# A change to a kernel

A Trainium2 kernel in raw Bass. Each change is traced through the code before it is run; then its result is given, and at the end why.

## The inputs

From the reference program:

~~~python
D_MODEL = 1024
BATCH = 1
SEQ = 1024
DEPTH = 1
N_MEM = 256
D_MIX = D_MODEL
CHUNK = 128
GM_GROUPS = 4
GM_WIDTH = D_MIX // 2
GM_DIM = GM_WIDTH // GM_GROUPS
SB_WIDTH = D_MIX - GM_WIDTH
SB_HEADS = 8
SB_HEAD_DIM = SB_WIDTH // SB_HEADS
Q_BLOCK = 128
IN_COLS = 2 * GM_WIDTH + 3 * SB_WIDTH
X_HEADS = 4
X_HEAD_DIM = D_MODEL // X_HEADS
D_FF = 4 * D_MODEL
EPS = 1e-6
kernel_name = "hybrid_gmlp_stickbreaking_memxattn_block"
_drawn_inputs = setup_inputs
def setup_inputs(seed: int = 0) -> dict:
    key = jax.random.key(seed)
    ks = jax.random.split(key, 20)
    f32 = jnp.float32
    def nrm(k, shape, scale):
        return jax.random.normal(k, shape, f32) * scale
    def gain(k, shape):
        return 1.0 + 0.02 * jax.random.normal(k, shape, f32)
    L = DEPTH
    return {
        "x": jax.random.normal(ks[0], (BATCH, SEQ, D_MODEL), f32),
        "mem": jax.random.normal(ks[1], (BATCH, N_MEM, D_MODEL), f32),
        "norm_mix_g": gain(ks[2], (L, D_MODEL)),
        "w_in": nrm(ks[3], (L, D_MODEL, IN_COLS), D_MODEL ** -0.5),
        "gm_v_norm_g": gain(ks[4], (L, GM_WIDTH)),
        "w_spatial": nrm(ks[5], (L, GM_GROUPS, CHUNK, CHUNK), 0.5 * CHUNK ** -0.5),
        "b_spatial": 1.0 + 0.01 * jax.random.normal(ks[6], (L, GM_GROUPS, CHUNK), f32),
        "head_norm_g": gain(ks[7], (L, D_MIX)),
        "w_out": nrm(ks[8], (L, D_MIX, D_MODEL), D_MIX ** -0.5),
        "norm_cross_g": gain(ks[9], (L, D_MODEL)),
        "norm_mem_g": gain(ks[10], (L, D_MODEL)),
        "w_cq": nrm(ks[11], (L, D_MODEL, D_MODEL), D_MODEL ** -0.5),
        "w_ckv": nrm(ks[12], (L, D_MODEL, 2 * D_MODEL), D_MODEL ** -0.5),
        "w_co": nrm(ks[13], (L, D_MODEL, D_MODEL), D_MODEL ** -0.5),
        "norm_ffn_g": gain(ks[14], (L, D_MODEL)),
        "w_ff1": nrm(ks[15], (L, D_MODEL, D_FF), D_MODEL ** -0.5),
        "w_ff2": nrm(ks[16], (L, D_FF, D_MODEL), D_FF ** -0.5),
        "norm_final_g": gain(ks[17], (D_MODEL,)),
    }
def setup_inputs(seed=0):
    import zlib
    import numpy as np
    out = dict(_drawn_inputs(seed))
    spreads = {}
    factors = {'norm_mix_g': 3.179,
     'gm_v_norm_g': 8.0,
     'b_spatial': 8.0,
     'head_norm_g': 3.79,
     'norm_cross_g': 8.0,
     'norm_mem_g': 8.0,
     'norm_ffn_g': 3.796,
     'norm_final_g': 2.864}
    for name, (base, spread) in spreads.items():
        noise = np.random.default_rng([zlib.crc32(name.encode()), seed]).standard_normal(out[name].shape)
        drawn = base * np.exp(spread * noise) if base else spread * noise
        out[name] = __import__('jax').numpy.asarray(drawn.astype(out[name].dtype))
    for name, factor in factors.items():
        out[name] = (out[name] * factor).astype(out[name].dtype)
    return out
~~~

## The kernel

This version passes the check below. Parts that the changes do not touch are left out, as marked.

~~~python
import concourse.bass as bass
from concourse import mybir
from concourse.alu_op_type import AluOpType as ALU
import numpy as np
F32 = mybir.dt.float32
F32R = mybir.dt.float32r
ACT = mybir.ActivationFunctionType
AX = mybir.AxisListType
P = 128
D = 1024
SEQ = 1024
TB = SEQ // P
KC = D // P
HALF = 512
GROUPS = 4
HEADS = 8
HD = 64
PAIRS = HEADS // 2
# ... lines 19 to 29 left out
N_V = 0
N_QK = N_V + 8
N_GV = N_QK + 4 * PAIRS
N_U = N_GV + 8
N_OUT = N_U + 8
N_CQ = N_OUT + 16
N_CK = N_CQ + 16
N_CV = N_CK + 16
N_CO = N_CV + 16
N_FF = N_CO + 16
# ... lines 40 to 46 stand in the diff
    def counted(m):
        if N_QK <= m < N_GV or N_CQ <= m < N_CV or m >= N_FF:
            return m % 2 == 0
        return m % 8 < 7
    return sum(counted(m) for m in range(n + 1))
# ... lines 52 to 57 stand in the diff
    base = (nc.sbuf_base + 31) // 32 * 32
    A0 = base
    B0 = A0 + 64 * KB
    H0 = B0 + 64 * KB
    WS0 = H0 + 32 * KB
    RAW0 = WS0 + 32 * KB
    MISC0 = RAW0 + 8 * KB
    misc_at = [MISC0]
    def at(name, shape, dtype, offset):
        return nc.alloc_sbuf_tensor_at(name, shape, dtype, offset=offset)
    def misc(name, shape, dtype=F32):
        t = at(name, shape, dtype, misc_at[0])
        misc_at[0] += (4 * int(np.prod(shape[1:])) + 31) // 32 * 32
        return t
    AT_ = at("actA", [P, 2, KC, SEQ], F32R, A0)
    BT_ = at("actB", [P, 2, KC, SEQ], F32R, B0)
    XSA = at("stageA", [P, KC, SEQ], F32, A0 + 32 * KB)
# ... lines 75 to 80 stand in the diff
    M_W = [896, 1024]
    BE_W = [640, 768, 896, 1024]
    MBUF = at("one_minus_beta", [P, sum(M_W)], F32, B0 + 48 * KB)
    NEGM = at("causal_neg", [P, P], F32, B0 + 48 * KB + 4 * sum(M_W))
    A_T_EVEN = misc_at[0]
    ATR = [misc("a_T_even", [P, 2, 7 * P], F32R), at("a_T_odd", [P, 2, SEQ], F32R, B0 + 56 * KB)]
# ... lines 87 to 98 stand in the diff
    MEMT = BT_[:, :, :, 0:N_MEM]
    K2T = BT_[:, :, :, N_MEM:2 * N_MEM]
    BF = at("actB_f32", [P, 2, KC, SEQ], F32, B0)
    def v2_at(part, mb, c):
        return BT_[:, part, 2 * mb + c, HALF:SEQ]
    def pt_at(v, part, mb):
        return BT_[:, part, 4 + 2 * (v % 2) + mb, HALF:SEQ]
    HID = at("hid_T", [P, 2, 4, SEQ], F32R, A0)
# ... lines 107 to 113 left out
    CG = misc("gains", [P, 5, KC])
# ... lines 115 to 118 left out
    G_MIX, G_HEAD, G_CROSS, G_MEM, G_FFN = range(5)
    PS = nc.alloc_psum_tensor("ps", [P, 8, HALF], F32)
    def f32(ap):
        return ap.bitcast(F32)
    S = {}
    def sem(name):
        S[name] = nc.alloc_semaphore(name)
        return S[name]
    raw_in = [sem(f"raw_in{i}") for i in range(RAW_SLOTS)]
    w_hi = sem("w_hi")
    w_lo_pool = sem("w_lo_pool")
    w_lo_dve = sem("w_lo_dve")
    w_used = sem("w_used")
    const_in = sem("const_in")
    const_made = sem("const_made")
    x_in = [sem(f"x_in{t}") for t in range(TB)]
    class Norm:
        def __init__(self, name):
            self.squared = sem(name + "_squared")
            self.mean = sem(name + "_mean")
            self.rstd = sem(name + "_rstd")
            self.scaled = sem(name + "_scaled")
            self.turned = sem(name + "_turned")
            self.hi = sem(name + "_hi")
            self.lo = sem(name + "_lo")
    n_x, n_h1, n_mem, n_h2, n_fin = (Norm(n) for n in ("x", "h1", "mem", "h2", "fin"))
    v_done, v_hi, v_lo = sem("v_done"), sem("v_hi"), sem("v_lo")
    proj_done, qk_hi, qk_lo, qk_now = sem("proj_done"), sem("qk_hi"), sem("qk_lo"), sem("qk_now_ready")
    z_done, z_masked, sig, scanned, a_done = sem("z_done"), sem("z_masked"), sem("sig"), sem("scanned"), sem("a_done")
# ... lines 148 to 154 stand in the diff
    a_squared, a_summed, a_mean, a_rstd, a_scaled = (sem("a_" + n) for n in ("squared", "summed", "mean", "rstd", "scaled"))
    mt_turned, mt_hi, mt_lo = sem("mt_turned"), sem("mt_hi"), sem("mt_lo")
    x2_in = [sem(f"x_again{t}") for t in range(TB)]
    wout_done, wout_added = sem("wout_done"), sem("wout_added")
    q2_done, q2_hi, q2_lo = sem("q2_done"), sem("q2_hi"), sem("q2_lo")
    mem_in = sem("mem_in")
    k2_done, k2_hi, k2_lo = sem("k2_done"), sem("k2_hi"), sem("k2_lo")
    v2_done, v2_hi, v2_lo = sem("v2_done"), sem("v2_hi"), sem("v2_lo")
    xs_done, xs_max, xs_neg, xs_exp, xs_inv, xs_prob = (sem("xs_" + n) for n in ("done", "max", "neg", "exp", "inv", "prob"))
    xt_done, xt_hi, xt_lo, xo_done, xo_hi, xo_lo = (sem(n) for n in ("xt_done", "xt_hi", "xt_lo", "xo_done", "xo_hi", "xo_lo"))
    down_done, down_added = sem("down_done"), sem("down_added")
    ff1_done, ff_relu, ff_sq, hid_hi, hid_lo = (sem(n) for n in ("ff1_done", "ff_relu", "ff_sq", "hid_hi", "hid_lo"))
    gf_in, y_made, y_out = sem("gf_in"), sem("y_made"), sem("y_out")
    def wait_lo(eng, n, more=0):
        eng.wait_ge(w_lo_dve if lo_on_vector(n) else w_lo_pool, lo_count(n) + more)
    def tok(tb, n=1):
        return slice(tb * P, (tb + n) * P)
    def xs(stage, tb):
        return stage[:, :, tok(tb)]
    def split_hi(out, src, gain=None):
        if gain is None:
            return nc.scalar.activation(out, src, ACT.Copy)
        return nc.scalar.activation(out, src, ACT.Copy, scale=gain)
    def split_lo(out, src, hi, gain=None):
        if gain is None:
            return nc.vector.tensor_tensor(out, src, f32(hi), ALU.subtract)
        return nc.vector.scalar_tensor_tensor(out, src, gain, f32(hi), ALU.mult, ALU.subtract)
    def freed(n):
        if n < N_QK:
            return (w_used, used_count(n)) if n < 7 else (v_done, TB)
        if n < N_GV:
            pair, j = divmod(n - N_QK, 4)
            return (w_used, used_count(n)) if j % 2 == 0 else (proj_done, 4 * pair + j + 1)
        for first, done in ((N_GV, gv_done), (N_U, u_done), (N_OUT, wout_done), (N_OUT + 8, wout_done), (N_CO, down_done), (N_CO + 8, down_done)):
# ... lines 189 to 200 left out
        return (w_used, used_count(n)) if kh == 0 else (ff1_done, 4 + f + 1)
    def place_free(n):
        if n < WS_SLOTS:
            return None
        if n < N_QK + 4:
            return freed(n - 8)
# ... lines 207 to 224 stand in the diff
    def unit_of(w, kh, c):
        return w.rearrange("(k p) n -> p k n", p=P)[:, 4 * kh:4 * kh + 4, bass.ds(c, P)]
    block = nc.Block()
    with block:
        @block.sync
        def _(sp):
            def load(n, src, more=0, unit=False):
# ... lines 232 to 236 left out
                sp.dma_start(dst, src).then_inc(raw_in[n % 4], 16)
# ... lines 238 to 278 left out
        def _(pool):
# ... lines 280 to 287 left out
            def row_rstd(norm, tb, width=D, src=SS, dst=RS):
# ... lines 289 to 291 left out
                pool.tensor_tensor(dst[:, tb:tb + 1], dst[:, tb:tb + 1], NEGH[:, 0:1], ALU.pow).then_inc(norm.rstd, 1)
# ... lines 293 to 299 left out
            for j in range(4):
                weight_lo(pool, N_QK + j)
            def weigh(u, s):
                tb = s % TB
                w = (tb + 1) * P
# ... lines 305 to 323 stand in the diff
            def group_rstd(which, tb, n, width, summed, mean, rstd):
                pool.wait_ge(summed, tb + 1)
                s, r = ST[:, 0, which, tb, 0:n], ST[:, 1, which, tb, 0:n]
# ... lines 327 to 335 stand in the diff
                if tb == TB - 1:
                    for n in range(N_CQ, N_CQ + 2):
                        weight_lo(pool, n)
                row_rstd(n_h1, tb)
            for n in range(N_CQ + 2, N_CQ + 8):
                weight_lo(pool, n)
# ... lines 342 to 372 left out
        def _(act):
# ... lines 374 to 380 left out
            def evac_turned(norm, tb, dst, gain, count0=0):
                for b in range(2):
                    act.wait_ge(norm.turned, 2 * tb + b + 1)
                    for k in range(4 * b, 4 * b + 4):
                        last = split_hi(dst[:, 0, k, tok(tb)], PS[:, 2 + b, tok(k % 4)], CG[:, gain, k:k + 1])
# ... lines 386 to 407 left out
            for j in range(4):
                weight_hi(act, N_QK + j)
            evac_v(TB - 1)
            def evac_proj(j, i4, dst, bank):
                act.wait_ge(proj_done, i4 + j + 1)
# ... lines 413 to 418 stand in the diff
                    n = min(4, tb + 1 - 4 * g) * P
                    count = groups_before(s) + g + 1 + g24
                    act.wait_ge(t_done, count)
                    if g == 0 and not (isinstance(u, int) and u < 2):
                        act.wait_ge(pv_done, u - 1)
                    split_hi(ATR[tb % 2][:, 0, g * HALF:g * HALF + n], PS[:, 4 + g, 0:n]).then_inc(at_hi, 1)
            def sigmoids(u, s):
                tb = s % TB
                w = (tb + 1) * P
                z0 = 2 * (s % 2)
                m0, b0 = sum(M_W[:s % 2]), sum(BE_W[:s % 4])
                zp = PS[:, z0:z0 + 2, :].rearrange("p b n -> p (b n)")[:, 0:w]
                act.wait_ge(z_masked, u + 1)
                nc.scalar.activation(BEBUF[:, b0:b0 + w], zp, ACT.Sigmoid, scale=Z_SCALE).then_inc(sig, 1)
                if not (isinstance(u, int) and u < 2):
                    act.wait_ge(a_done, u - 1)
                nc.scalar.activation(MBUF[:, m0:m0 + w], zp, ACT.Sigmoid, scale=-Z_SCALE).then_inc(sig, 1)
            act.wait_ge(v_lo, TB)
            for u in range(4):
# ... lines 438 to 508 stand in the diff
            def evac_merged(i, tb, half):
                act.wait_ge(mt_turned, i + 1)
                for k in range(4):
                    last = split_hi(AT_[:, 0, 4 * half + k, tok(tb)], PS[:, 2 + i % 2, tok(k)],
                                    CG[:, G_HEAD, 4 * half + k:4 * half + k + 1])
# ... lines 514 to 528 stand in the diff
                square_a(tb)
            gelu_u(5)
            evac_merged(4, 4, 1)
            evac_merged(5, 0, 0)
            gelu_u(6)
# ... lines 534 to 692 left out
        def _(dve):
# ... lines 694 to 716 left out
            def lo_proj(j, i4, dst, bank):
                dve.wait_ge(qk_hi, i4 + j + 1)
                half = slice((j % 2) * HALF, (j % 2 + 1) * HALF)
                split_lo(dst[:, j // 2, 1, half], PS[:, bank, :], dst[:, j // 2, 0, half]).then_inc(qk_lo, 1)
            def take_qk(i, half):
                dve.wait_ge(z_done, 16 * i)
                dve.wait_ge(qk_lo, 4 * i + 4)
                t = slice(half * HALF, (half + 1) * HALF)
                nc.vector.tensor_copy(QKC[:, :, :, t], QKN[:, :, :, t]).then_inc(qk_now, 1)
            for j in range(4):
                lo_proj(j, 0, QKC, 4 + j)
            def scan(u, s):
                w = (s % TB + 1) * P
                m0 = sum(M_W[:s % 2])
                dve.wait_ge(sig, 2 * u + 2)
                m = MBUF[:, m0:m0 + w][:, ::-1]
                nc.vector.tensor_tensor_scan(m, m, m, 1.0, ALU.mult, ALU.bypass).then_inc(scanned, 1)
            def sum_o(u, s, head):
                dve.wait_ge(pv_done, u + 1)
                nc.vector.tensor_reduce(O[:, s % TB, bass.ds(head * HD, HD)], PS[:, 6, 0:2 * HD].rearrange("p (a d) -> p d a", a=2),
                                        AX.X, ALU.add).then_inc(o_done, 1)
            def lo_a(s, g24):
                tb = s % TB
                for g in range(1 if tb < 4 else 2):
                    n = min(4, tb + 1 - 4 * g) * P
                    dve.wait_ge(at_hi, groups_before(s) + g + 1 + g24)
                    keys = slice(g * HALF, g * HALF + n)
                    split_lo(ATR[tb % 2][:, 1, keys], PS[:, 4 + g, 0:n], ATR[tb % 2][:, 0, keys]).then_inc(at_lo, 1)
            def mask(u, s):
                tb = s % TB
                b, c = 2 * (s % 2) + tb // 4, (tb % 4) * P
                dve.wait_ge(z_done, u + 1)
                nc.vector.tensor_tensor(PS[:, b, c:c + P], PS[:, b, c:c + P], NEGM[:, :], ALU.add).then_inc(z_masked, 1)
            dve.wait_ge(const_made, 5)
            for u in range(5):
                if u >= 4:
                    lo_a(u - 4, 0)
# ... lines 754 to 807 stand in the diff
                    c = 4 * half + k
                    last = split_lo(AT_[:, 1, c, tok(tb)], PS[:, 2 + i % 2, tok(k)], AT_[:, 0, c, tok(tb)], CG[:, G_HEAD, c:c + 1])
                last.then_inc(mt_lo, 1)
            def gate(half, g):
                dve.wait_ge(mix_done, 4 * half + g + 1)
                dve.wait_ge(u_gelu, 4 * half + 4)
                u = U[:, 4 * half:4 * half + 4, tok(g)]
                nc.vector.scalar_tensor_tensor(u, PS[:, 4 + g, :].rearrange("p (c d) -> p c d", c=4), BSP[:, g:g + 1], u,
                                               ALU.add, ALU.mult).then_inc(gated, 1)
            def finish_a(half):
                for tb in range(4 * half, 4 * half + 4):
                    group_sum(a_squared, 2, tb, GROUPS, a_summed)
                    if tb > 4 * half:
# ... lines 821 to 827 stand in the diff
            lo_merged(4, 4, 1)
            lo_merged(5, 0, 0)
            lo_merged(6, 5, 1)
            lo_merged(7, 1, 0)
# ... lines 832 to 974 left out
        def _(pe):
            mm = nc.tensor.matmul
            def three(out, w_hi_, w_lo_, m_hi, m_lo, first, last, between=iter(())):
                mm(out, w_hi_, m_hi, start=first, stop=False)
                next(between, None)
                mm(out, w_hi_, m_lo, start=False, stop=False)
                next(between, None)
                return mm(out, w_lo_, m_hi, start=False, stop=last)
            def turn(chunk, bank, ks):
                for q, k in enumerate(ks):
                    last = nc.tensor.transpose(PS[:, bank, tok(q)], chunk(k), ident[:, :])
                return last
# ... lines 987 to 992 left out
            def token_major(src, tb, bank, n0, done, last_block):
                for k in range(KC):
                    if tb == 0:
                        wait_lo(pe, n0 + k)
                    last = three(PS[:, bank, :], src[:, 0, k, tok(tb)], src[:, 1, k, tok(tb)], WS[:, k, 0, :], WS[:, k, 1, :],
                                 k == 0, k == KC - 1)
                    if last_block and k < KC - 1:
                        last.then_inc(w_used, 1)
                last.then_inc(done, 1)
            def feature_major(src, bank, place, n0, more, cols, done, first_half, last_half):
                for k in range(KC):
# ... lines 1004 to 1007 left out
                    last = three(PS[:, bank, 0:width], w[:, 0, :], w[:, 1, :], src[:, 0, k, cols], src[:, 1, k, cols], k == 0, k == KC - 1)
                    if last_half and k == 3:
                        last.then_inc(w_used, 1)
                last.then_inc(done, 1)
# ... lines 1012 to 1015 left out
            for tb in range(TB):
                pe.wait_ge(n_x.lo, 2 * tb + 2)
                if tb >= 2:
                    pe.wait_ge(v_lo, tb - 1)
# ... lines 1020 to 1027 stand in the diff
                    if j % 2 == 0 and k % 4 == 0:
                        wait_lo(pe, N_QK + place, 4 * pair)
                    w = WS[:, place, :, tok(k % 4)]
                    last = three(PS[:, bank, :], w[:, 0, :], w[:, 1, :], AT_[:, 0, k, halves[j % 2]], AT_[:, 1, k, halves[j % 2]],
                                 k == 0, k == KC - 1, between)
                    if j % 2 == 1 and k == 3:
                        last.then_inc(w_used, 1)
# ... lines 1035 to 1046 stand in the diff
                rows = slice(HD * hh, HD * hh + HD)
                w = (tb + 1) * P
                for b in range(1 if w <= HALF else 2):
                    keys = slice(b * HALF, min(w, (b + 1) * HALF))
                    last = three(PS[:, 2 * (s % 2) + b, 0:keys.stop - keys.start],
                                 QKC[rows, 0, 0, tok(tb)], QKC[rows, 0, 1, tok(tb)], QKC[rows, 1, 0, keys], QKC[rows, 1, 1, keys], True, True, between)
                last.then_inc(z_done, 1)
            def turn_a(u, s, g24, between=iter(())):
# ... lines 1055 to 1057 left out
                for g in range(1 if tb < 4 else 2):
                    if not (isinstance(u, int) and u == 0) and g <= (s - 1) % TB // 4:
                        pe.wait_ge(at_lo, groups_before(s - 1) + g + 1 + g24)
                    for k in range(4 * g, min(4 * g + 4, tb + 1)):
                        next(between, None)
                        last = nc.tensor.transpose(PS[:, 4 + g, tok(k % 4)], BEBUF[:, b0 + k * P:b0 + (k + 1) * P], ident[:, :])
                    last.then_inc(t_done, 1)
            def values(u, s, g24, head):
                tb = s % TB
                if s:
                    pe.wait_ge(o_done, u)
                for sb in range(tb + 1):
                    if sb % 4 == 0:
                        pe.wait_ge(at_lo, groups_before(s) + sb // 4 + 1 + g24)
                    for part in range(2):
                        last = mm(PS[:, 6, 0:2 * HD], ATR[tb % 2][:, part, tok(sb)], VHL[:, sb, head, :],
                                  start=sb == 0 and part == 0, stop=sb == tb and part == 1)
                        if sb == tb and part == 1:
                            last.then_inc(pv_done, 1)
                        yield
            pe.wait_ge(v_lo, TB)
            for u in range(4):
# ... lines 1080 to 1114 stand in the diff
                merged_at[tb, half] = i
                if half == 1:
                    pe.wait_ge(os_scaled, tb + 1)
                else:
                    pe.wait_ge(a_scaled, tb + 1)
                if i >= 2:
                    pe.wait_ge(mt_lo, i - 1)
                else:
# ... lines 1123 to 1140 stand in the diff
                if tb == 4:
                    mix(0)
            mix(1)
            turn_merged(7, 1)
            turn_merged(3, 0)
            pe.wait_ge(u_gelu, TB)
# ... lines 1147 to 1296 left out
~~~

## The check

Each version is built for the chip and then run in the instruction-level simulator with its race detector on. The run must end, and the outputs must be finite and agree with the reference within bounds. A version can fail by a data race, a semaphore race, a deadlock, NaN or inf, wrong values, a read of memory that it has not written, or a refusal by the build. The simulator fills memory that was never written with NaN and refuses most reads of bytes that still belong to an earlier tile. The race detector takes semaphore waits and drains, with what follows from them, as order. Queue order serves between TensorE's matmuls and transposes, except in the row-tile case below; on another engine it does not order a compute instruction's write after an earlier compute instruction's read, whatever the distance. It also counts as data races, when nothing orders them, two engines on one PSUM bank and 32-partition quadrant, reads included; two matmuls from different row tiles of one tiling mode into one bank and quadrant; and two Pool instructions in which different Q7 cores both read or both write the same 16 partitions, the cores being counted from each operand's start partition. A wait on an engine's compute instruction covers its earlier compute instructions. Most reads of SBUF or PSUM bytes last written under another tensor's name are refused, padding included.

## Change 1, to the kernel above

~~~diff
--- before.py
+++ after.py
@@ -40,7 +40,7 @@
 RAW_SLOTS = 4
 WS_SLOTS = 8
 def lo_on_vector(n):
-    return N_GV + 4 <= n < N_CQ or N_CO + 8 <= n < N_FF or N_CK + 8 <= n < N_CO and n % 2 == 1
+    return N_U <= n < N_CQ or N_CO + 8 <= n < N_FF or N_CK + 8 <= n < N_CO and n % 2 == 1
 def lo_count(n):
     return sum(lo_on_vector(m) == lo_on_vector(n) for m in range(n + 1))
 def used_count(n):
@@ -52,6 +52,21 @@
 def groups_before(s):
     head, tb = divmod(s, TB)
     return head * 12 + (tb if tb < 4 else 4 + 2 * (tb - 4))
+PARTS = {0: ((1, 3), (1, 4)), 1: ((1, 5), (1, 6)), 2: ((1, 7),),
+         3: ((2, 0), (2, 1)), 4: ((2, 2), (2, 3)), 5: ((2, 4), (2, 5)), 6: ((2, 6), (2, 7)),
+         7: ((3, 0), (3, 1), (3, 2)), 8: ((3, 3), (3, 4), (3, 5)), 9: ((3, 6), (3, 7)),
+         11: ((0, 0), (0, 1)), 12: ((0, 2), (0, 3)), 13: ((0, 4), (0, 5)), 14: ((0, 6), (0, 7)), 15: ((1, 0), (1, 1), (1, 2))}
+EVACUATE = {2: 1, 6: 2, 9: 3, 14: 0}
+V_STEPS = (3, 3, 3, 3, 3, 2, 2, 1)
+V_START = 12
+def v_chunks(pair, t):
+    step = 16 * (pair - (PAIRS - 2)) + t - V_START
+    for tb, n in enumerate(V_STEPS):
+        if 0 <= step < n:
+            each = -(-KC // n)
+            return [(tb, k) for k in range(each * step, min(KC, each * (step + 1)))]
+        step -= n
+    return []
 def build(nc, x, mem, norm_mix_g, w_in, gm_v_norm_g, w_spatial, b_spatial, head_norm_g, w_out,
           norm_cross_g, norm_mem_g, w_cq, w_ckv, w_co, norm_ffn_g, w_ff1, w_ff2, norm_final_g, y):
     KB = 1024
@@ -75,6 +90,7 @@
     XSB = at("stageB", [P, KC, SEQ], F32, B0 + 32 * KB)
     H = at("h", [P, TB, D], F32, H0)
     WS = at("w_split", [P, WS_SLOTS, 2, HALF], F32R, WS0)
+    WGV = at("w_split_gv", [P, 4, 2, HALF], F32R, H0)
     RAW = at("w_raw", [P, RAW_SLOTS, HALF], F32, RAW0)
     VHL = at("v_parts", [P, TB, HEADS, 2 * HD], F32R, B0)
     O = at("attn_out", [P, TB, HALF], F32, B0 + 32 * KB)
@@ -87,12 +103,13 @@
     BEBUF = at("beta", [P, sum(BE_W)], F32, WS0 + 16 * KB)
     QKN = at("qk_next", [P, 2, 2, SEQ], F32R, H0)
     QKC = at("qk_now", [P, 2, 2, SEQ], F32R, H0 + 16 * KB)
-    VN = at("v_norm", [P, 2, TB, HALF], F32R, B0)
+    VN = at("v_norm", [P, TB, 2, HALF], F32R, B0)
+    GV = at("v_gelu", [P, TB, 2, HALF], F32, B0)[:, :, 0, :]
     U = at("u_gated", [P, TB, HALF], F32, B0 + 48 * KB)
     WT = at("w_spatial_T", [P, 2, GROUPS, P], F32R, H0 + 16 * KB)
     WSP = at("w_spatial_masked", [P, GROUPS, P], F32, H0 + 20 * KB)
     GB = at("v_gain", [P, HALF], F32, H0 + 22 * KB)
-    GV = at("gelu_v", [P, 2, HALF], F32, H0 + 24 * KB)
+    SQV = at("squares_v", [P, HALF], F32, H0 + 24 * KB)
     SQ = at("squares", [P, HALF], F32, H0 + 28 * KB)
     ST = at("stats", [P, 2, 3, TB, HEADS], F32, H0 + 30 * KB)
     XM = [at("mem_tile0", [P, KC, P], F32, A0 + 7 * 4 * KB), at("mem_tile1", [P, KC, P], F32, A0 + 32 * KB + 7 * 4 * KB)]
@@ -148,7 +165,7 @@
     t_done, at_hi, at_lo, pv_done, o_done = sem("t_done"), sem("at_hi"), sem("at_lo"), sem("pv_done"), sem("o_done")
     wsp_in, wsp_masked, wt_turned, wt_hi, wt_lo = (sem(n) for n in ("wsp_in", "wsp_masked", "wt_turned", "wt_hi", "wt_lo"))
     gb_in = sem("gb_in")
-    gv_done, gv_gelu, gv_squared, gv_summed, gv_mean, gv_rstd = (sem("gv_" + n) for n in ("done", "gelu", "squared", "summed", "mean", "rstd"))
+    gv_done, gv_copied, gv_gelu, gv_squared, gv_summed, gv_mean, gv_rstd = (sem("gv_" + n) for n in ("done", "copied", "gelu", "squared", "summed", "mean", "rstd"))
     gv_gained, gv_scaled, vn_hi, vn_lo = sem("gv_gained"), sem("gv_scaled"), sem("vn_hi"), sem("vn_lo")
     os_squared, os_summed, os_mean, os_rstd, os_scaled = (sem("o_" + n) for n in ("squared", "summed", "mean", "rstd", "scaled"))
     u_done, u_gelu, mix_done, gated = sem("u_done"), sem("u_gelu"), sem("mix_done"), sem("gated")
@@ -207,18 +224,23 @@
         if n < N_GV + 4:
             return freed(n - 4)
         if n < N_GV + 8:
+            return qk_now, 2 * (PAIRS - 1)
+        if N_U + 4 <= n < N_U + 8:
             return t_done, 24 * PAIRS
         return freed(n - 8)
+    def place_of(n):
+        if N_GV + 4 <= n < N_GV + 8:
+            return WGV[:, n - N_GV - 4]
+        return WS[:, n % 4 if N_QK <= n < N_GV else n % 8]
     def weight_hi(act, n):
         act.wait_ge(raw_in[n % 4], 16 * (n // 4 + 1))
         free = place_free(n)
         if free:
             act.wait_ge(*free)
-        split_hi(WS[:, n % 8 if not N_QK <= n < N_GV else n % 4, 0, :], RAW[:, n % 4, :]).then_inc(w_hi, 1)
+        split_hi(place_of(n)[:, 0, :], RAW[:, n % 4, :]).then_inc(w_hi, 1)
     def weight_lo(eng, n):
         eng.wait_ge(w_hi, n + 1)
-        place = n % 8 if not N_QK <= n < N_GV else n % 4
-        return eng.tensor_tensor(WS[:, place, 1, :], RAW[:, n % 4, :], f32(WS[:, place, 0, :]), ALU.subtract).then_inc(
+        return eng.tensor_tensor(place_of(n)[:, 1, :], RAW[:, n % 4, :], f32(place_of(n)[:, 0, :]), ALU.subtract).then_inc(
             w_lo_dve if lo_on_vector(n) else w_lo_pool, 1)
     def cols_of(w, k, c):
         return w[k * P:(k + 1) * P, c:c + HALF]
@@ -305,19 +327,21 @@
                 m0, b0 = sum(M_W[:s % 2]), sum(BE_W[:s % 4])
                 pool.wait_ge(scanned, u + 1)
                 pool.tensor_tensor(BEBUF[:, b0:b0 + w - 1], BEBUF[:, b0:b0 + w - 1], MBUF[:, m0 + 1:m0 + w], ALU.mult).then_inc(a_done, 1)
+            for j in range(4):
+                weight_lo(pool, N_QK + 4 + j)
             for u in range(1, 4):
                 weigh(u - 1, u - 1)
-            with pool.Fori(0, PAIRS - 1) as i:
+            with pool.Fori(0, PAIRS - 2) as i:
                 for t in range(16):
                     weigh(16 * i + 3 + t, (3 + t) % 16)
-                    if t < 2:
-                        for j in (2 * t, 2 * t + 1):
-                            pool.wait_ge(w_hi, N_QK + 4 + j + 1 + 4 * i)
+                    if t in (5, 12):
+                        for j in ((0, 1) if t == 5 else (2, 3)):
+                            pool.wait_ge(w_hi, N_QK + 8 + j + 1 + 4 * i)
                             pool.tensor_tensor(WS[:, j, 1, :], RAW[:, j, :], f32(WS[:, j, 0, :]), ALU.subtract).then_inc(w_lo_pool, 1)
-            for t in range(12 + 1):
-                weigh(16 * (PAIRS - 1) + 3 + t, (3 + t) % 16)
-                if t < 4:
-                    weight_lo(pool, N_GV + t)
+            for t in range(16 + 12 + 1):
+                weigh(16 * (PAIRS - 2) + 3 + t, (3 + t) % 16)
+                for k in {5: (0, 1), 11: (2, 3), 12: (4, 5), 13: (6, 7)}.get(t, ()):
+                    weight_lo(pool, N_GV + k)
             pool.wait_ge(wsp_in, 16)
             pool.affine_select(out=WSP[:, :, :], in_=WSP[:, :, :], compare_op=ALU.is_ge, fill=0.0, base=0,
                                pattern=[[0, GROUPS], [-1, P]], channel_multiplier=1).then_inc(wsp_masked, 1)
@@ -327,9 +351,15 @@
                 pool.tensor_scalar(r, s, 1.0 / width, EPS, ALU.mult, ALU.add).then_inc(mean, 1)
                 pool.wait_ge(mean, tb + 1)
                 pool.tensor_tensor(r, r, NEGH[:, 0:n], ALU.pow).then_inc(rstd, 1)
+            pool.wait_ge(gb_in, 16)
             for tb in range(TB):
                 group_rstd(1, tb, HEADS, HD, os_summed, os_mean, os_rstd)
                 group_rstd(0, tb, GROUPS, P, gv_summed, gv_mean, gv_rstd)
+                pool.tensor_tensor(GV[:, tb, :], GV[:, tb, :], GB[:, :], ALU.mult).then_inc(gv_gained, 1)
+                pool.wait_ge(os_rstd, tb + 1)
+                o = O[:, tb, :].rearrange("p (g d) -> p g d", g=HEADS)
+                r = ST[:, 1, 1, tb, 0:HEADS].rearrange("p (g a) -> p g a", a=1).to_broadcast([P, HEADS, HD])
+                pool.tensor_tensor(o, o, r, ALU.mult).then_inc(os_scaled, 1)
             for tb in range(TB):
                 group_rstd(2, tb, GROUPS, P, a_summed, a_mean, a_rstd)
             for tb in range(TB):
@@ -413,6 +443,8 @@
                 split_hi(dst[:, j // 2, 0, (j % 2) * HALF:(j % 2 + 1) * HALF], PS[:, bank, :]).then_inc(qk_hi, 1)
             for j in range(4):
                 evac_proj(j, 0, QKC, 4 + j)
+            for j in range(4):
+                weight_hi(act, N_QK + 4 + j)
             def attn_a_hi(u, s, g24):
                 tb = s % TB
                 for g in range(1 if tb < 4 else 2):
@@ -438,71 +470,59 @@
                 if u >= 3:
                     attn_a_hi(u - 3, u - 3, 0)
                 sigmoids(u, u)
-            with act.Fori(0, PAIRS - 1) as i:
+                if u == 2:
+                    evac_proj(0, 4, QKN, 7)
+            with act.Fori(0, PAIRS - 2) as i:
                 for t in range(16):
                     s = 1 + t
                     attn_a_hi(16 * i + s, s % 16, 24 * i + 24 * (s // 16))
-                    if t < 2:
-                        for j in (2 * t, 2 * t + 1):
-                            act.wait_ge(raw_in[j], 16 * (N_QK // 4 + 2) + 16 * i)
+                    if t in (4, 11):
+                        for j in ((0, 1) if t == 4 else (2, 3)):
+                            act.wait_ge(raw_in[j], 16 * (N_QK // 4 + 3) + 16 * i)
                             if j % 2 == 0:
-                                act.wait_ge(w_used, used_count(N_QK + j) + 2 * i)
+                                act.wait_ge(w_used, used_count(N_QK + 4 + j) + 2 * i)
                             else:
-                                act.wait_ge(proj_done, 4 * i + j + 1)
+                                act.wait_ge(proj_done, 4 * i + 4 + j + 1)
                             split_hi(WS[:, j, 0, :], RAW[:, j, :]).then_inc(w_hi, 1)
-                    if t in (2, 4, 7, 10):
-                        j = (2, 4, 7, 10).index(t)
-                        evac_proj(j, 4 * i + 4, QKN, 7)
                     sigmoids(16 * i + 4 + t, (4 + t) % 16)
-            for t in range(12 + 3):
-                s = 1 + t
-                last = PAIRS - 1
-                attn_a_hi(16 * last + s, s, 24 * last)
-                if t < 4:
-                    weight_hi(act, N_GV + t)
-                if t < 12:
-                    sigmoids(16 * last + 4 + t, 4 + t)
-            act.wait_ge(z_done, 16 * PAIRS)
-            act.dma_start(WSP[:, :, :], w_spatial.rearrange("g t s -> t g s")).then_inc(wsp_in, 16)
-            act.dma_start(GB[:, :], gm_v_norm_g.rearrange("(a n) -> a n", a=1).to_broadcast([P, HALF])).then_inc(gb_in, 16)
-            for tb in range(4):
-                act.dma_start(H[:, tb, :], x[tok(tb), :]).then_inc(x2_in[tb], 16)
-            for k in range(4, KC):
-                weight_hi(act, N_GV + k)
-            def square_o(tb):
-                act.wait_ge(o_done, 16 * PAIRS)
-                if tb:
-                    act.wait_ge(gv_summed, tb)
-                nc.scalar.activation(SQ[:, :], O[:, tb, :], ACT.Square).then_inc(os_squared, 1)
-            def gelu_v(tb):
-                act.wait_ge(gv_done, tb + 1)
-                if tb >= 2:
-                    act.wait_ge(vn_lo, tb - 1)
-                nc.scalar.activation(GV[:, tb % 2, :], PS[:, tb % 2, :], ACT.Gelu_apprx_tanh).then_inc(gv_gelu, 1)
-            def square_v(tb):
-                act.wait_ge(gv_gelu, tb + 1)
-                act.wait_ge(os_summed, tb + 1)
-                nc.scalar.activation(SQ[:, :], GV[:, tb % 2, :], ACT.Square).then_inc(gv_squared, 1)
-            def hi_v(tb):
-                act.wait_ge(gv_scaled, tb + 1)
-                split_hi(VN[:, 0, tb, :], GV[:, tb % 2, :]).then_inc(vn_hi, 1)
-            for tb in range(TB):
-                if tb == 2:
-                    act.wait_ge(wt_turned, 1)
-                    split_hi(WT[:, 0, :, :], PS[:, 2, :].rearrange("p (g t) -> p g t", g=GROUPS)).then_inc(wt_hi, 1)
-                if tb < TB - 2:
-                    square_o(tb)
-                    gelu_v(tb)
-                    square_v(tb)
-                    hi_v(tb)
-            gelu_v(TB - 2)
+                    if t == 14:
+                        act.wait_ge(qk_now, 2 * i + 2)
+                    if t in EVACUATE:
+                        evac_proj(EVACUATE[t], 4 * i + (8 if t > 10 else 4), QKN, 7)
+            for pair in range(PAIRS - 2, PAIRS):
+                last = pair == PAIRS - 1
+                for t in range(15 if last else 16):
+                    s = 1 + t
+                    attn_a_hi(16 * pair + s, s % 16, 24 * pair + 24 * (s // 16))
+                    if not last:
+                        for k in {4: (0, 1), 10: (2, 3), 12: (4, 5, 6, 7)}.get(t, ()):
+                            weight_hi(act, N_GV + k)
+                    if not last or t < 12:
+                        sigmoids(16 * pair + 4 + t, (4 + t) % 16)
+                    if not last and t in EVACUATE and t < 10:
+                        evac_proj(EVACUATE[t], 4 * pair + 4, QKN, 7)
+                    if last and t == 13:
+                        act.wait_ge(z_done, 16 * PAIRS)
+                        act.dma_start(WSP[:, :, :], w_spatial.rearrange("g t s -> t g s")).then_inc(wsp_in, 16)
+                        act.dma_start(GB[:, :], gm_v_norm_g.rearrange("(a n) -> a n", a=1).to_broadcast([P, HALF])).then_inc(gb_in, 16)
             for k in range(KC):
                 weight_hi(act, N_U + k)
-            gelu_v(TB - 1)
-            for tb in range(TB - 2, TB):
-                square_o(tb)
-                square_v(tb)
-                hi_v(tb)
+            def norm_step(s):
+                if s < TB:
+                    if s == 0:
+                        act.wait_ge(o_done, 16 * PAIRS)
+                    else:
+                        act.wait_ge(os_summed, s)
+                    nc.scalar.activation(SQ[:, :], O[:, s, :], ACT.Square).then_inc(os_squared, 1)
+                    act.wait_ge(gv_copied, s + 1)
+                    nc.scalar.activation(GV[:, s, :], GV[:, s, :], ACT.Gelu_apprx_tanh).then_inc(gv_gelu, 1)
+                    act.wait_ge(gv_gelu, s + 1)
+                    if s:
+                        act.wait_ge(gv_summed, s)
+                    nc.scalar.activation(SQV[:, :], GV[:, s, :], ACT.Square).then_inc(gv_squared, 1)
+                if s:
+                    act.wait_ge(gv_scaled, s)
+                    split_hi(VN[:, s - 1, 1, :], GV[:, s - 1, :]).then_inc(vn_hi, 1)
             def gelu_u(tb):
                 act.wait_ge(u_done, tb + 1)
                 nc.scalar.activation(U[:, tb, :], PS[:, tb % 2, :], ACT.Gelu_apprx_tanh).then_inc(u_gelu, 1)
@@ -514,15 +534,20 @@
                 last.then_inc(mt_hi, 1)
             def square_a(tb):
                 act.wait_ge(gated, 4 * (tb // 4 + 1))
-                act.wait_ge(a_summed if tb else gv_summed, tb or TB)
+                act.wait_ge(a_summed if tb else os_summed, tb or TB)
                 nc.scalar.activation(SQ[:, :], U[:, tb, :], ACT.Square).then_inc(a_squared, 1)
-            gelu_u(0)
-            gelu_u(1)
-            evac_merged(0, 0, 1)
-            gelu_u(2)
-            evac_merged(1, 1, 1)
-            gelu_u(3)
-            evac_merged(2, 2, 1)
+            act.wait_ge(wt_turned, 1)
+            split_hi(WT[:, 0, :, :], PS[:, 2, :].rearrange("p (g t) -> p g t", g=GROUPS)).then_inc(wt_hi, 1)
+            for i in range(4):
+                norm_step(2 * i)
+                norm_step(2 * i + 1)
+                gelu_u(i)
+                if i == 0:
+                    for tb in range(4):
+                        act.dma_start(H[:, tb, :], x[tok(tb), :]).then_inc(x2_in[tb], 16)
+                else:
+                    evac_merged(i - 1, i - 1, 1)
+            norm_step(TB)
             gelu_u(4)
             evac_merged(3, 3, 1)
             for tb in range(4):
@@ -754,54 +779,60 @@
                 mask(u, u)
                 if u >= 1:
                     scan(u - 1, u - 1)
-            with dve.Fori(0, PAIRS - 1) as i:
+                if u == 3:
+                    lo_proj(0, 4, QKN, 7)
+            with dve.Fori(0, PAIRS - 2) as i:
                 for t in range(16):
                     sum_o(16 * i + t, t, 2 * i + t // 8)
                     lo_a((t + 1) % 16, 24 * i + 24 * ((t + 1) // 16))
-                    if t in (2, 4, 7, 10):
-                        lo_proj((2, 4, 7, 10).index(t), 4 * i + 4, QKN, 7)
                     mask(16 * i + 5 + t, (5 + t) % 16)
                     scan(16 * i + 4 + t, (4 + t) % 16)
-                    if t == 10:
-                        take_qk(i + 1, 0)
-                    if t == 11:
-                        take_qk(i + 1, 1)
-            last_pair = PAIRS - 1
-            for t in range(16):
-                u = 16 * last_pair + t
-                sum_o(u, t, 2 * last_pair + t // 8)
-                if t < 15:
-                    lo_a(1 + t, 24 * last_pair)
-                if t < 11:
-                    mask(u + 5, 5 + t)
-                if t < 12:
-                    scan(u + 4, 4 + t)
-            for k in range(4, KC):
-                weight_lo(dve, N_GV + k)
+                    if t in EVACUATE:
+                        lo_proj(EVACUATE[t], 4 * i + (8 if t > 10 else 4), QKN, 7)
+                    if t in (10, 11):
+                        take_qk(i + 1, t - 10)
+            for pair in range(PAIRS - 2, PAIRS):
+                last = pair == PAIRS - 1
+                for t in range(16):
+                    u = 16 * pair + t
+                    sum_o(u, t, 2 * pair + t // 8)
+                    if u + 1 < 16 * PAIRS:
+                        lo_a((1 + t) % 16, 24 * (pair + (1 + t) // 16))
+                    if u + 5 < 16 * PAIRS:
+                        mask(u + 5, (5 + t) % 16)
+                    if u + 4 < 16 * PAIRS:
+                        scan(u + 4, (4 + t) % 16)
+                    if not last and t in EVACUATE and t < 10:
+                        lo_proj(EVACUATE[t], 4 * pair + 4, QKN, 7)
+                    if not last and t in (10, 11):
+                        take_qk(pair + 1, t - 10)
+                    chunks = v_chunks(pair, t)
+                    if chunks and chunks[-1][1] == KC - 1:
+                        tb = chunks[-1][0]
+                        dve.wait_ge(gv_done, tb + 1)
+                        nc.vector.tensor_copy(GV[:, tb, :], PS[:, 7, :]).then_inc(gv_copied, 1)
+            for k in range(KC):
+                weight_lo(dve, N_U + k)
             def group_sum(src_sem, which, tb, n, done):
                 dve.wait_ge(src_sem, tb + 1)
-                nc.vector.tensor_reduce(ST[:, 0, which, tb, 0:n], SQ[:, :].rearrange("p (g d) -> p g d", g=n), AX.X, ALU.add).then_inc(done, 1)
+                nc.vector.tensor_reduce(ST[:, 0, which, tb, 0:n], (SQV if which == 0 else SQ)[:, :].rearrange("p (g d) -> p g d", g=n), AX.X, ALU.add).then_inc(done, 1)
             def group_scale(which, tb, n, rstd, tile, done):
                 dve.wait_ge(rstd, tb + 1)
                 v = tile.rearrange("p (g d) -> p g d", g=n)
                 r = ST[:, 1, which, tb, 0:n].rearrange("p (g a) -> p g a", a=1).to_broadcast([P, n, HALF // n])
                 nc.vector.tensor_tensor(v, v, r, ALU.mult).then_inc(done, 1)
-            dve.wait_ge(gb_in, 16)
-            for tb in range(TB):
-                if tb == 2:
-                    dve.wait_ge(wt_hi, 1)
-                    split_lo(WT[:, 1, :, :], PS[:, 2, :].rearrange("p (g t) -> p g t", g=GROUPS), WT[:, 0, :, :]).then_inc(wt_lo, 1)
-                if tb == TB - 2:
-                    for k in range(KC):
-                        weight_lo(dve, N_U + k)
-                group_sum(os_squared, 1, tb, HEADS, os_summed)
-                group_sum(gv_squared, 0, tb, GROUPS, gv_summed)
-                group_scale(1, tb, HEADS, os_rstd, O[:, tb, :], os_scaled)
-                nc.vector.tensor_tensor(GV[:, tb % 2, :], GV[:, tb % 2, :], GB[:, :], ALU.mult).then_inc(gv_gained, 1)
-                dve.wait_ge(gv_gained, tb + 1)
-                group_scale(0, tb, GROUPS, gv_rstd, GV[:, tb % 2, :], gv_scaled)
-                dve.wait_ge(vn_hi, tb + 1)
-                split_lo(VN[:, 1, tb, :], GV[:, tb % 2, :], VN[:, 0, tb, :]).then_inc(vn_lo, 1)
+            def norm_step(s):
+                if s < TB:
+                    group_sum(os_squared, 1, s, HEADS, os_summed)
+                    group_sum(gv_squared, 0, s, GROUPS, gv_summed)
+                if s:
+                    tb = s - 1
+                    dve.wait_ge(gv_gained, tb + 1)
+                    group_scale(0, tb, GROUPS, gv_rstd, GV[:, tb, :], gv_scaled)
+                    dve.wait_ge(vn_hi, tb + 1)
+                    split_lo(VN[:, tb, 0, :], GV[:, tb, :], VN[:, tb, 1, :]).then_inc(vn_lo, 1)
+            dve.wait_ge(wt_hi, 1)
+            split_lo(WT[:, 1, :, :], PS[:, 2, :].rearrange("p (g t) -> p g t", g=GROUPS), WT[:, 0, :, :]).then_inc(wt_lo, 1)
             def lo_merged(i, tb, half):
                 dve.wait_ge(mt_hi, i + 1)
                 for k in range(4):
@@ -821,7 +852,12 @@
                         group_scale(2, tb - 1, GROUPS, a_rstd, U[:, tb - 1, :], a_scaled)
                 group_scale(2, 4 * half + 3, GROUPS, a_rstd, U[:, 4 * half + 3, :], a_scaled)
             for i in range(4):
-                lo_merged(i, i, 1)
+                norm_step(2 * i)
+                norm_step(2 * i + 1)
+                if i:
+                    lo_merged(i - 1, i - 1, 1)
+            norm_step(TB)
+            lo_merged(3, 3, 1)
             for g in range(GROUPS):
                 gate(0, g)
             finish_a(0)
@@ -1020,8 +1056,8 @@
                 token_major(AT_, tb, tb % 2, N_V, v_done, tb == TB - 1)
                 if tb + 2 < TB:
                     turn_block(n_x, tb + 2, XSA)
-            def project(j, ks, pair, bank, between=iter(())):
-                for k in ks:
+            def project(chunks, pair, bank, between=iter(())):
+                for j, k in chunks:
                     place = 2 * (j // 2) + k // 4
                     if k == 0 and not (isinstance(pair, int) and pair == 0):
                         pe.wait_ge(qk_lo, 4 * pair + j)
@@ -1035,12 +1071,25 @@
                     if k == KC - 1:
                         last.then_inc(proj_done, 1)
             for j in range(4):
-                project(j, range(KC), 0, 4 + j)
+                project([(j, k) for k in range(KC)], 0, 4 + j)
+            def v_product(chunks, between):
+                for tb, k in chunks:
+                    if k == 0:
+                        pe.wait_ge(*((gv_copied, tb) if tb else (qk_lo, 4 * PAIRS)))
+                    if tb == 0:
+                        wait_lo(pe, N_GV + k)
+                    w = place_of(N_GV + k)
+                    last = three(PS[:, 7, :], AT_[:, 0, k, tok(tb)], AT_[:, 1, k, tok(tb)], w[:, 0, :], w[:, 1, :],
+                                 k == 0, k == KC - 1, between)
+                    if k == KC - 1:
+                        last.then_inc(gv_done, 1)
+                    elif tb == TB - 1:
+                        last.then_inc(w_used, 1)
             def logits(u, s, pair, between=iter(())):
                 hh, tb = divmod(s, TB)
                 if isinstance(u, int) and u == 0:
                     pe.wait_ge(qk_lo, 4)
-                elif s in (0, TB // 2 - 1) and not isinstance(u, int):
+                elif s in (0, TB // 2 - 1) and not (isinstance(pair, int) and pair == 0):
                     pe.wait_ge(qk_now, 2 * pair - 1 + (s > 0))
                 if not (isinstance(u, int) and u < 2):
                     pe.wait_ge(sig, 2 * u - 2)
@@ -1080,35 +1129,35 @@
                 logits(u, u, 0)
                 if u >= 3:
                     turn_a(u - 3, u - 3, 0)
-            PARTS = {1: (0, range(4)), 2: (0, range(4, 8)), 3: (1, range(4)), 4: (1, range(4, 8)),
-                     5: (2, range(3)), 6: (2, range(3, 6)), 7: (2, range(6, 8)), 8: (3, range(3)), 9: (3, range(3, 6)), 10: (3, range(6, 8))}
-            with pe.Fori(0, PAIRS - 1) as i:
+                for t in ((11,), (12,), (13, 14), (15,))[u]:
+                    project(PARTS[t], 1, 7)
+            with pe.Fori(0, PAIRS - 2) as i:
                 for t in range(16):
                     value_steps = values(16 * i + t, t, 24 * i, 2 * i + t // TB)
                     logits(16 * i + 4 + t, (4 + t) % 16, i + (4 + t) // 16)
                     turn_a(16 * i + 1 + t, (1 + t) % 16, 24 * i + 24 * (t // 15), value_steps)
-                    if t in PARTS:
-                        project(*PARTS[t], i + 1, 7, value_steps)
+                    project(PARTS.get(t, ()), i + (2 if t > 10 else 1), 7, value_steps)
                     for _ in value_steps:
                         pass
                 pe.wait_ge(o_done, 16 * i + 16)
-            for t in range(16):
-                u = 16 * (PAIRS - 1) + t
-                value_steps = values(u, t, 24 * (PAIRS - 1), 2 * (PAIRS - 1) + t // TB)
-                if t < 12:
-                    logits(u + 4, 4 + t, PAIRS - 1)
-                if t < 15:
-                    turn_a(u + 1, 1 + t, 24 * (PAIRS - 1), value_steps)
-                for _ in value_steps:
-                    pass
+            for pair in range(PAIRS - 2, PAIRS):
+                for t in range(16):
+                    u = 16 * pair + t
+                    value_steps = values(u, t, 24 * pair, 2 * pair + t // TB)
+                    if u + 4 < 16 * PAIRS:
+                        logits(u + 4, (4 + t) % 16, pair + (4 + t) // 16)
+                    if u + 1 < 16 * PAIRS:
+                        turn_a(u + 1, (1 + t) % 16, 24 * (pair + t // 15), value_steps)
+                    if pair < PAIRS - 1 and t < 10:
+                        project(PARTS[t], pair + 1, 7, value_steps)
+                    v_product(v_chunks(pair, t), value_steps)
+                    for _ in value_steps:
+                        pass
+                if pair < PAIRS - 1:
+                    pe.wait_ge(o_done, 16 * pair + 16)
             pe.wait_ge(sig, 2 * 16 * PAIRS)
-            for tb in range(TB):
-                if tb >= 2:
-                    pe.wait_ge(gv_gelu, tb - 1)
-                token_major(AT_, tb, tb % 2, N_GV, gv_done, tb == TB - 1)
-                if tb == 1:
-                    pe.wait_ge(wsp_masked, 1)
-                    turn(lambda g: WSP[:, g, :], 2, range(GROUPS)).then_inc(wt_turned, 1)
+            pe.wait_ge(wsp_masked, 1)
+            turn(lambda g: WSP[:, g, :], 2, range(GROUPS)).then_inc(wt_turned, 1)
             merged_at = {}
             def turn_merged(tb, half):
                 i = len(merged_at)
@@ -1123,18 +1172,19 @@
                     pe.wait_ge(wt_lo, 1)
                 turn(lambda k: (O if half else U)[:, tb, tok(k)], 2 + i % 2, range(4)).then_inc(mt_turned, 1)
             def mix(half):
-                pe.wait_ge(vn_lo, TB)
+                pe.wait_ge(vn_lo, 4 * half + 4)
                 for g in range(GROUPS):
                     if half == 0:
-                        pe.wait_ge((at_lo, at_lo, o_done, qk_lo)[g], (24 * PAIRS, 24 * PAIRS, 16 * PAIRS, 4 * PAIRS)[g])
+                        pe.wait_ge((at_lo, at_lo, o_done, gv_copied)[g], (24 * PAIRS, 24 * PAIRS, 16 * PAIRS, TB)[g])
                     else:
                         pe.wait_ge(gated, g + 1)
-                    v = VN[:, :, 4 * half:4 * half + 4, tok(g)]
-                    three(PS[:, 4 + g, :], WT[:, 0, g, :], WT[:, 1, g, :], v[:, 0], v[:, 1], True, True).then_inc(mix_done, 1)
+                    v = VN[:, 4 * half:4 * half + 4, :, tok(g)]
+                    three(PS[:, 4 + g, :], WT[:, 0, g, :], WT[:, 1, g, :], v[:, :, 1], v[:, :, 0], True, True).then_inc(mix_done, 1)
             AFTER_U = {1: [(0, 1)], 2: [(1, 1)], 3: [(2, 1)], 4: [(3, 1)], 5: [(4, 1), (0, 0)], 6: [(5, 1), (1, 0)],
                        7: [(6, 1), (2, 0)]}
             for tb in range(TB):
-                pe.wait_ge(u_gelu if tb >= 2 else gv_gelu, tb - 1 if tb >= 2 else TB)
+                if tb >= 2:
+                    pe.wait_ge(u_gelu, tb - 1)
                 token_major(AT_, tb, tb % 2, N_U, u_done, tb == TB - 1)
                 for at_tb, half in AFTER_U.get(tb, ()):
                     turn_merged(at_tb, half)
~~~

### Trace

1. Hunks in order.
   - `lo_on_vector`: N_GV+4..7 go to Pool; N_U stays on VectorE.
   - `PARTS`, `EVACUATE`, `V_STEPS`, `v_chunks`: new schedule for q/k projection and v product.
   - New overlays: `WGV` at H0 (16 KB), `VN` re-laid as [TB, 2, HALF], `GV` a view at B0, `SQV` at H0+24K. New semaphore `gv_copied`.
   - `place_free`, `place_of`, `weight_hi`, `weight_lo`: places for GV and U weights.
   - Pool: weight splits moved; gain and O scaling taken over.
   - ACT: evacuations moved, `norm_step`, later DMAs.
   - DVE: evacuations, `gv_copied` copies, `norm_step`.
   - PE: `project` by chunks, `v_product` in bank 7, `mix` waits and indices.

2. Does GV overwrite live attention values? `VHL` has 8 heads × 128 × 4 B = 4096 B per token block at B0, and `GV[:, tb, :]` takes the first 2048 B of each, which is heads 0..3. `v_chunks` starts at step 0 = pair 2, t=12, and pairs 2 and 3 read heads 4..7. The DVE copy follows `dve.wait_ge(gv_done, tb + 1)`, which PE raises after its head 0..3 reads. The bytes of heads 4..7 are first overwritten by `split_hi(VN[:, s - 1, 1, :]...)`, after `act.wait_ge(o_done, 16 * PAIRS)`. No live value is lost.

3. Chunk arithmetic: V_STEPS sums to 20 = 4 steps of pair 2 plus 16 of pair 3. n=3 gives (0-2), (3-5), (6,7); n=2 gives 4+4; n=1 gives 8. A negative step stays negative and returns []. The last block runs at pair 3, t=15. `w_used` rises for k=0..6 at tb=7, seven times, which equals the seven m with m%8<7 in `counted`.

4. q/k chunks. Each j covers k=0..7: j=0 at t=11..14, j=1 at t=15,0,1,2, j=2 at 3..6, j=3 at 7..9. Prologue: u=0,1,2,3 run 11; 12; 13 and 14; 15. Chunk (0,0) of pair 1 waits qk_lo 4. At u=3, (1,0) waits qk_lo 5, from `lo_proj(0, 4, QKN, 7)` in DVE's u=3. That needs mask(3), hence logits(3), which PE issued earlier, and scan(2), hence sig 6, raised by `sigmoids(2)` before `evac_proj(0, 4, QKN, 7)`. No cycle forms.

5. Loop, i=0. (2,0) at t=3 waits qk_lo 4+2=6. DVE at t=2 first needs mask(7), thus logits(7), issued first in PE's t=3. (0,0) of pair 2 at t=11 waits qk_lo 8, reached by DVE t=9. (1,0) at t=15 waits 9, from DVE t=14, whose mask(19) needs the logits(19) that opens PE t=15. i=1 shifts each by 4. In pair 2, t<10 finishes pair 3, leaving qk_lo=16.

6. Weights. `N_QK // 4 + 3` = 5: n=N_QK+8=16 gives 16//4+1=5. The free conditions name weights N_QK+4+j+4i: the w_used for (1,3) comes at t=0 and proj_done 4i+6 at t=2, before ACT t=4; (3,3) and proj_done 4i+8 come by t=9, before ACT t=11. The static N_QK+4..7 go through `freed(n - 4)` with pair 0, already projected. Two trips cover N_QK+8..15, so none is skipped or doubled.

7. Can QKN be overwritten too early at t=14? ACT has `act.wait_ge(qk_now, 2 * i + 2)`; take_qk(i+1) in both halves has raised exactly that. DVE's own low-part write comes after its earlier read, and queue order alone would not serve. It waits qk_hi 4i+9, which ACT raises after that qk_now wait, so the write is ordered.

8. WGV lies over QKN. `return qk_now, 2 * (PAIRS - 1)` asks 6, after DVE's pair 2 t=11. ACT asks this at t=12. DVE t=11 needs mask(48), thus logits(48), which needs qk_now 5 (DVE t=10) and sig 94 (sigmoids(46), ACT t=10). RAW for N_GV+6 depends on Pool's low part of N_GV+2 at t=11 after weigh(46), which needs scan(46) from DVE t=10. PE t=13 needs weights 3..5: Pool does 4,5 after weigh(47). PE t=14 needs 6,7, after weigh(48), whose sigmoid follows ACT's t=12 weight work. The chain closes. SP's waits are left out; its unchanged code cannot be checked here.

9. Bank 7: tb=0 waits `qk_lo, 4 * PAIRS`; later blocks wait gv_copied tb. For tb=1 at pair 2 t=15, DVE's copy at t=14 needs only mask(51), whose logits come first in PE t=15. `mix` takes bank 7 after gv_copied 8. Banks 4 and 5 wait at_lo 96, and bank 6 waits o_done 64. Against PSUM collisions these waits are what counts, since the Trainium skill's PSUM page treats any two engines on one bank and quadrant as an error, reads included.

10. U weights. N_U+0..3 use slots 0..3 after the GV uses; N_U+4..7 lie over BEBUF and wait t_done 96 = 8×12. DVE splits N_U in order, agreeing with `lo_count`; Pool's order V, QK, GV, CQ also agrees. The exact return for GV in `freed` is partly left out.

11. Norm chain for s=0,1. ACT's SQ rewrite waits os_summed s and the SQV rewrite waits gv_summed s. Pool's gain waits gv_summed through `group_rstd`, so ACT's square has finished reading GV. Pool explicitly waits os_rstd before reading r; O is free by os_summed. DVE waits gv_rstd and gv_gained, then scales; ACT waits gv_scaled; DVE waits vn_hi and writes `VN[:, tb, 0, :]` exactly over its GV source. This is an elementwise tensor_tensor with the same addresses, and every earlier reader is ordered. GV is read only under v_gelu, VN only under v_norm. Operands on Pool are all SBUF.

12. Does the late phase stall? ACT finishes the U weights, waits wt_turned, then norms 0,1 and gelu_u(0). DVE splits U weights, then takes wt_hi. PE turns WSP before U. ACT's norm_step(1) needs gv_scaled 1, from DVE's norm_step(1) after sums ACT has already enabled. evac_merged(0) follows gelu_u(1); PE turns it after U block 1 with os_scaled 1. Turn 2 needs mt_lo 1, from DVE at i=1. mix(0) at tb=4 needs vn_lo 4, available in DVE's i=2. All advance.

13. H0..H0+16K is reloaded from x only after gelu_u(0), hence u_done 1, hence every WGV read is past. SQV (24K-26K), SQ (28K-30K) and ST (30K-31.5K) do not overlap. WSP and GB DMAs wait z_done 64, freeing QKC. The waits for H[4..7] are left out.

14. `mix` view: `VN[:, 0:4, :, tok(g)]` is [P,4,2,128]; index 1 is high, 0 is low, giving 512 columns. `three(..., v[:, :, 1], v[:, :, 0])` passes high then low, as written. mix(1) waits vn_lo 8.

15. No fault was found. The riskiest access is GV over VHL during attention, closed by the head split and the gv_done wait; next is QKN at t=14, closed by `act.wait_ge(qk_now, 2 * i + 2)`. Residual risk sits in the unprinted SP and H reload waits. The forecast is a pass.

Verdict before the run: it passes the check (chance of passing: 85 in 100).

### Result

The version passed the check.

## Why change 1 passed

A near version failed with a data race:

~~~text
RaceCondition: Single-core race (core 0)
READ(squares_73) without proper synchronization with prior op WRITE(squares_73) which is Activation instruction #381, but this READ is only synchronized with Activation instructions through #380.
Prior Instruction I-1993 : ACT Activation wait:S[o_summed]>=1 out=[dt.float32@squares_73_set:[[512, 128], [1, 512]]] in=[dt.float32@attn_out_58_set+512:[[4096, 128], [1, 512]], 0, 1, 0] func=ActivationFunctionType.Square  update:S[o_squared]++1
[cut]
~~~

From that version to this one:

~~~diff
--- before.py
+++ after.py
@@ -816,5 +816,5 @@
             def group_sum(src_sem, which, tb, n, done):
                 dve.wait_ge(src_sem, tb + 1)
-                nc.vector.tensor_reduce(ST[:, 0, which, tb, 0:n], SQ[:, :].rearrange("p (g d) -> p g d", g=n), AX.X, ALU.add).then_inc(done, 1)
+                nc.vector.tensor_reduce(ST[:, 0, which, tb, 0:n], (SQV if which == 0 else SQ)[:, :].rearrange("p (g d) -> p g d", g=n), AX.X, ALU.add).then_inc(done, 1)
             def group_scale(which, tb, n, rstd, tile, done):
                 dve.wait_ge(rstd, tb + 1)
~~~

The fragile place is the pair of squares buffers in `norm_step`. ACT writes O squares to `SQ`, then GV squares to `SQV`, and at the next step rewrites `SQ` after only `act.wait_ge(os_summed, s)`. That wait covers VectorE's O sum, not its GV sum. It is enough here because `group_sum` reads `(SQV if which == 0 else SQ)`, and the next `SQV` write waits `gv_summed, s`.

The near version read `SQ` in both sums. Its message shows ACT #381 writing `squares` from `attn_out` at offset 512 (so `O[:, 1, :]`) after `o_summed>=1`. VectorE's read was ordered only through #380. That read is likely the GV sum of block 0: it waits `gv_squared` 1, raised by the ACT square just before. Besides racing, that sum would take O squares instead of GV squares (wrong values: not run).

In the kernel before the change one `SQ` served both, because `square_v` waited `os_summed, tb + 1` and `square_o` waited `gv_summed, tb`.

The deciding rule, stated in the check and shown by the message, is that a read and a write of the same bytes on different engines need order from semaphore waits and drains, with what follows from them, that covers the earlier instruction. The Trainium skill also says that engines synchronize only through semaphores.

On a chip. No chip run of this version is shown, and a pass in the simulator leaves that open.

The trace in hindsight. The forecast was right. Step 11 decided the squares chain: it gave `SQ` the wait os_summed and `SQV` the wait gv_summed. It did not quote the selector in `group_sum`, the line whose absence broke the near version, and step 15 ranked other accesses as riskiest. Step 9 is false in "DVE's copy at t=14 needs only mask(51)": that copy also waits `gv_done` 1 and follows `sum_o` 46, `lo_a` 15 and `scan` 50 on VectorE; no cycle results. Steps 8 and 13 left SP's loads and the H[4..7] waits unseen, and step 10 part of `freed`; the pass settles those doubts for the simulator only.

To carry over. When a change splits a shared scratch buffer in two and loosens the rewrite waits, check each reader on the other engine: which of the two names it reads, and whether the next write of that name waits on that reader's own semaphore.
